# A change to a kernel

A Trainium2 kernel in raw Bass. Each change is traced through the code before it is run; then its result is given, and at the end why.

## The inputs

From the reference program:

~~~python
D_MODEL = 2048
BATCH = 1
SEQ = 256
DEPTH = 2
CHUNK = 64
EXPAND = 2
D_INNER = EXPAND * D_MODEL
HEAD_DIM = 128
N_HEADS = D_INNER // HEAD_DIM
N_LEFT_CHUNKS = 8
BAND = (N_LEFT_CHUNKS + 1) * CHUNK
REL_CLIP = 256
N_REL = 2 * REL_CLIP + 1
Q_BLOCK = 128
N_A_LAYERS = DEPTH // 2
N_B_LAYERS = DEPTH - N_A_LAYERS
EPS = 1e-6
NEG_INF = -1e30
N_META = 16
D_MIX = D_MODEL
CONV_W = D_MIX // 4
CONV_K = 31
HEAD_DIM_2 = 64
N_HEADS_2 = (D_MIX // 2) // HEAD_DIM_2
N_KV = 4
GROUP = N_HEADS_2 // N_KV
ATT_W = N_HEADS_2 * HEAD_DIM_2
KV_W = N_KV * HEAD_DIM_2
WINDOW = 128
BLOCK = 128
ROT_DIM = HEAD_DIM_2 // 4
ROPE_THETA = 500000.0
LRU_W = D_MIX // 4
LRU_HEADS = 8
LRU_HEAD_DIM = LRU_W // LRU_HEADS
LRU_CONV_K = 4
LRU_C = 8.0
IN_WIDTHS = (CONV_W, CONV_W, CONV_W,
             ATT_W, KV_W, KV_W, ATT_W,
             LRU_W, LRU_W)
IN_TOTAL = sum(IN_WIDTHS)
OUT_IN = CONV_W + ATT_W + LRU_W
LN_EPS = 1e-5
DEEPNORM_ALPHA = (2.0 * DEPTH) ** 0.25
NEG_INF_2 = -1e30
def setup_inputs(seed=0):
    out = dict(first_inputs(seed))
    for name, value in second_inputs(seed + 1).items():
        if name != "x":
            out[name + "_2"] = value
    return out
def setup_inputs(seed=0):
    import zlib
    import numpy as np
    out = dict(_drawn_inputs(seed))
    spreads = {}
    factors = {'a_norm': 8.0,
     'a_rel_bias': 8.0,
     'kv_norm': 8.0,
     'f_w': 2.912,
     'b_norm': 8.0,
     'final_norm': 2.888,
     'ln_in_g_2': 2.863,
     'conv_dw_b_2': 8.0,
     'conv_ln_g_2': 52.633,
     'conv_ln_b_2': 52.553,
     'conv_pw_b_2': 38.531,
     'attn_sinks_2': 48.367,
     'lru_conv_b_2': 8.0,
     'lru_ba_2': 200.0,
     'lru_bx_2': 64.0,
     'ln_in_b_2': 4.008}
    for name, (base, spread) in spreads.items():
        noise = np.random.default_rng([zlib.crc32(name.encode()), seed]).standard_normal(out[name].shape)
        drawn = base * np.exp(spread * noise) if base else spread * noise
        out[name] = __import__('jax').numpy.asarray(drawn.astype(out[name].dtype))
    for name, factor in factors.items():
        out[name] = (out[name] * factor).astype(out[name].dtype)
    return out
~~~

## The kernel

This version passes the check below. Parts that the changes do not touch are left out, as marked.

~~~python
from contextlib import ExitStack
import concourse.bass as bass
from concourse import mybir
import itertools
import numpy as np
F32 = mybir.dt.float32
F32R = mybir.dt.float32r
ALU = mybir.AluOpType
ACT = mybir.ActivationFunctionType
AX_X = mybir.AxisListType.X
P = 128
D = 2048
KT = D // P
S = 256
META = 16
T = S + META
# ... lines 17 to 20 left out
PIECES = 4
PK = KT // PIECES
# ... lines 23 to 26 left out
LN_EPS = 1e-5
# ... lines 28 to 35 left out
DEPTH = 2
HD = 64
# ... lines 38 to 42 left out
CT = 4
# ... lines 44 to 50 left out
U_K, U_V, U_Q, U_PAIR, U_CGATE = 4, 5, 6, 10, 18
# ... lines 52 to 63 left out
CONV_D = CT * P
# ... lines 65 to 68 left out
RAW_T = T + 2
SIDE = KT * RAW_T
# ... lines 71 to 78 left out
    head = np.arange(P) % 2
# ... lines 80 to 89 left out
    half = ROT // 2
    inv = (np.float32(500000.0) ** (-np.arange(half, dtype=np.float32) / np.float32(half))).astype(np.float32)
    angle = np.arange(T, dtype=np.float32)[None, :] * inv[:, None]
    cos, sin = np.ones((P, T), np.float32), np.zeros((P, T), np.float32)
# ... lines 94 to 100 left out
    perm = np.zeros((P, P), np.float32)
# ... lines 102 to 120 left out
    def take(self, *shape):
        n = int(np.prod(shape))
        flat = self.tensor[:, self.at:self.at + n]
        self.at += n
        assert self.at <= self.tensor.shape[1], self.at
        if len(shape) == 1:
            return flat
        names = "abc"[:len(shape)]
        sizes = {x: s for x, s in zip(names, shape)}
        return flat.rearrange(f"p ({' '.join(names)}) -> p {' '.join(names)}", **sizes)
# ... lines 131 to 142 left out
def build_program(nc, io, const_at):
    with ExitStack() as ctx:
        def sb(name, shape, dt=F32):
            return ctx.enter_context(nc.sbuf_tensor(name, shape, dt))
        def sem(name):
            return ctx.enter_context(nc.semaphore(name))
# ... lines 149 to 153 left out
        scratch = sb("scratch", [P, 18680])
        consts = sb("consts", [P, 2 * P])
        gains = sb("gains", [P, len(VECTORS) * KT])
        proj = ctx.enter_context(nc.psum_tensor("proj", [P, 4, 512], F32))
        ps_s = ctx.enter_context(nc.psum_tensor("ps_s", [P, 2, 512], F32))
        ps_t = ctx.enter_context(nc.psum_tensor("ps_t", [P, 2, 512], F32))
        cum_dram = nc.dram_tensor("cumulative_log_forget", (HEADS, S), F32).ap()
        ident, ones = consts[:, 0:P], consts[:, P:2 * P]
# ... lines 162 to 173 left out
        bias = one.take(2, 384)
# ... lines 175 to 188 left out
        before = p_t.rearrange("p a b -> p (a b)")
# ... lines 190 to 200 left out
        val, glu, a_gates = slots[:, 0:4, :], slots[:, 4:8, :], slots[:, 0:8, :]
        c_gates = slots[:, 0:4, :]
        att = slots[:, 8:16, :]
        k_spread = slots[:, 16:20, :]
        lru_r, r_gates = slots[:, 20:24, :], slots[:, 24:28, :]
        lru_t = slots[:, 16:20, :]
        r_pad = two.take(CT, T + 3)
        c_pad = two.take(CT, T + TAPS - 1)
        lru_i, lru_a = r_pad[:, :, 3:3 + T], c_pad[:, :, TAPS - 1:TAPS - 1 + T]
        v_all = two.take(2, KV_HEADS * HD)
        ptm = two.take(T)
        two.at = 10752
        mask_2 = two.take(2 * META + 3 * P)
        cos, sin = two.take(T), two.take(T)
        perm = two.take(P)
        spread = two.take(4, P)
        twice, head_of = two.take(4 * META), two.take(2)
        conv = two.take(CT, T)
        v_meta = two.take(KV_HEADS, P)
        temp0 = two.at
        s2 = two.take(146 + T, 2)
        pt2 = two.take(2, 384)
        sm_even = two.take(META + 1, 2)
        turn_t = two.take(2, T)
        v_turned_meta = turn_t.rearrange("p a b -> p (a b)")[:, 0:KV_HEADS * HD]
        rc = two.take(CT, T)
        c_mu, c_mean, c_rstd = turn_t[:, 0, :], turn_t[:, 1, :], turn_t[:, 0, :]
# ... lines 228 to 234 left out
        sinks = two.take(DEPTH, HEADS_2)
        vecs = two.take(DEPTH, VEC_ROWS)
        tap_columns = two.take(DEPTH, TAPS * CT)
        lru_c8 = two.take(2, DEPTH, CT)
        small = two.take(4, DEPTH, CT)
        half_ln = two.take(DEPTH, 2, CT)
        neg_max = two.take(3, 2)
        sums_2 = two.take(3, 2)
# ... lines 243 to 245 left out
        conv_sq = two.take(2, T)
        sms = [sm_even, two.take(META + 1, 2)]
# ... lines 248 to 263 left out
        sides = [operand[:, n * SIDE:(n + 1) * SIDE].rearrange("p (k n) -> p k n", n=RAW_T) for n in range(4)]
# ... lines 265 to 267 left out
        gate_tanh_of = [a_gates[:, 4:8, :], tanh_2[0], tanh_2[0], tanh_2[1], tanh_2[0]]
        conv_squares = lru_a
# ... lines 270 to 274 left out
        proj_free = sem("proj_free")
# ... lines 276 to 368 left out
        q_rotated = sem("q_rotated")
        sinks_in = sem("sinks_in")
        scores_2_done = sem("scores_2_done")
        neg_max_ready = sem("neg_max_ready")
        exp_2_done = sem("exp_2_done")
        recip_2_ready = sem("recip_2_ready")
# ... lines 375 to 378 left out
        ptm_ready = sem("ptm_ready")
        o_2_done = sem("o_2_done")
        o_2_taken = sem("o_2_taken")
        c_summed = sem("c_summed")
        c_mu_ready = sem("c_mu_ready")
        c_centred = sem("c_centred")
        c_squared = sem("c_squared")
        c_sq_summed = sem("c_sq_summed")
        c_mean_ready = sem("c_mean_ready")
        c_root_ready = sem("c_root_ready")
        c_scaled = sem("c_scaled")
        c_affine = sem("c_affine")
        gate_tanh = sem("gate_tanh")
        gate_used = sem("gate_used")
        y_ready = sem("y_ready")
        y_ready_pool = sem("y_ready_pool")
        y_hi_ready = sem("y_hi_ready")
# ... lines 396 to 431 left out
        SHIFT_BANKS = (((1, ps_t[:, 0, :]), (2, ps_t[:, 1, :]), (3, ps_s[:, 0, :])),
# ... lines 433 to 536 left out
        def _(pool):
# ... lines 538 to 563 left out
            pool.memset(c_pad[:, :, 0:TAPS - 1], 0.0).then_inc(pads_ready, 1)
            for l in range(DEPTH):
                pool.wait_ge(lru_gates, l + 1)
                pool.wait_ge(rc_tap, 4 * l + 4)
# ... lines 568 to 574 stand in the diff
            act.sem_inc(o_2_taken, 1)
            def split_hi(unit, s):
# ... lines 577 to 579 left out
                act.activation(w_hi[:, s], w_raw[:, s], ACT.Copy).then_inc(hi_ready, 1)
# ... lines 581 to 749 left out
            def hi(count):
                for _ in range(count):
# ... lines 752 to 755 left out
                    act.activation(w_hi[:, s], w_raw[:, s], ACT.Copy).then_inc(hi_ready, 1)
            for l in range(DEPTH):
                p0 = PIECE_2 + LAYER_PIECES * l
# ... lines 759 to 775 stand in the diff
                def take_raw(unit):
                    dst = k_raw if unit == U_K else v_raw if unit == U_V else slots[:, 2 * unit:2 * unit + 2, :]
                    take(unit, dst, 0.5 if unit < 4 else 1.0, raw_sides[:, unit])
                def square(c):
# ... lines 780 to 782 left out
                    act.activation(ln_sq[min(c, 1)], x_res[:, 4 * c:4 * c + 4, :], ACT.Square).then_inc(ln_squared, 1)
                def affine(c):
                    act.wait_ge(ln_scaled, 4 * l + c + 1)
                    for k in range(4 * c, 4 * c + 4):
                        m = act.activation(x_res[:, k, :], x_res[:, k, :], ACT.Identity, scale=gain_in[:, k:k + 1],
                                           bias=shift_in[:, k:k + 1])
# ... lines 789 to 855 left out
# ... lines 856 to 877 stand in the diff
                    act.wait_ge(neg_max_ready, n + 1)
# ... lines 879 to 915 stand in the diff
                    unit = U_PAIR + i
                    hi(1)
                    if i >= 1:
# ... lines 919 to 931 stand in the diff
# ... lines 932 to 934 left out
                    if i == 2:
                        w = VEC["lru_conv_w"]
                        for t in range(CT):
                            b = VEC["lru_conv_b"] + t
                            m = act.activation(rc[:, t, :], r_pad[:, t, 0:T], ACT.Identity, scale=vec[:, w + t:w + t + 1],
                                               bias=vec[:, b:b + 1])
# ... lines 941 to 947 stand in the diff
                        for t in range(CT):
# ... lines 949 to 952 left out
                            banks = (ps_s, proj[:, 2 * ((o0 + 17) % 2):2 * ((o0 + 17) % 2) + 2], ps_t, ps_s)[t]
# ... lines 954 to 961 left out
                    if i == 7:
# ... lines 963 to 973 left out
                        gate_tanhs(2, a_gates[:, 0:4, :])
                    hi(1)
# ... lines 976 to 986 stand in the diff
                copy_turned(7)
                copy_turned_meta(7)
                gate_tanhs(3, a_gates[:, 4:8, :])
# ... lines 990 to 1009 stand in the diff
                gate_tanhs(4, conv)
                hi(1)
# ... lines 1012 to 1018 stand in the diff
                act.wait_ge(proj_free, o0 + U_CGATE + 1 + 3)
                gate_tanhs(5, c_gates)
# ... lines 1021 to 1023 left out
                for half in range(2):
                    act.wait_ge(pieces_used, p0 + N_PW + half + 1 + PIECES)
                    banks = (ps_t, ps_s)[half]
# ... lines 1027 to 1033 stand in the diff
                    act.wait_ge(y_ready, 4 * l + 3 + half)
                    hi_of(conv[:, 2 * half:2 * half + 2, :], slice(12 + 2 * half, 14 + 2 * half))
# ... lines 1036 to 1040 left out
                def chunk_stats(j):
# ... lines 1042 to 1045 left out
                    for t in range(2):
                        m = act.activation(conv_sq[:, t, 0:UNIT_N].rearrange("p (k f) -> p k f", k=2), z[:, t], ACT.Copy,
                                           accum_out=chunk_sum[:, t, j:j + 1])
# ... lines 1049 to 1087 left out
        def _(pe):
# ... lines 1089 to 1253 left out
            def products(out, s, kk, cols, hi, lo, first, last):
                pe.matmul(out, w_hi[:, s, kk, cols], hi, start=first, stop=False)
                pe.matmul(out, w_hi[:, s, kk, cols], lo, start=False, stop=False)
                return pe.matmul(out, w_lo[:, s, kk, cols], hi, start=False, stop=last)
            next_piece = itertools.count(PIECE_2)
            def next_split():
# ... lines 1260 to 1285 stand in the diff
                        pe.wait_ge(gain_summed, OUT_N + 1)
                    pe.wait_ge(ln_summable, OUT_N * l + 1)
                    pe.matmul(ps_s[:, 0, 0:T], ones, ln_sums[:, 0, :], start=True, stop=False)
                    pe.matmul(ps_s[:, 0, 0:T], ones, ln_sums[:, 1, :], start=False, stop=True).then_inc(ln_summed, 1)
                def square_sums():
                    pe.wait_ge(squares_added, 3 * l + 3)
                    for k in range(4):
                        m = pe.matmul(ps_s[:, 1, 0:T], ones, ln_sq[0][:, k, :], start=k == 0, stop=k == 3)
# ... lines 1294 to 1308 stand in the diff
                    pe.wait_ge(kv_ready, 2 * l + 1)
# ... lines 1310 to 1328 left out
                def exchange_queries(r, banks):
                    pe.wait_ge(proj_free, o0 + U_Q + r + 3)
                    if r == 0:
                        pe.wait_ge(v_all_ready, 3 * l + 3)
# ... lines 1333 to 1339 stand in the diff
                    pieces(U_Q, norm, (chunk,))
                    if chunk == 1:
# ... lines 1342 to 1357 left out
                def score(i):
                    pe.wait_ge(q_rotated, 4 * l + (3 if i == 0 else 4))
# ... lines 1360 to 1362 left out
                    q = [att[HD * h:HD * h + HD, i, :] for h in range(2)]
                    k = [k_spread[HD * h:HD * h + HD, i // 2, :] for h in range(2)]
# ... lines 1365 to 1373 stand in the diff
                    pe.wait_ge(o_2_taken, PAIRS_2 * l + i + 1)
# ... lines 1375 to 1380 left out
                    pe.transpose(ps_t[0:2 * META, 0, 3 * P:4 * P], s2[:, 0:META, :].rearrange("p c h -> p (c h)"), ident)
# ... lines 1382 to 1387 stand in the diff
                                 sms[i % 2][0:META, 0:META, :].rearrange("p c h -> p (c h)"), ident[0:META, 0:META]).then_inc(small_turned, 1)
                def head_values(i):
                    pe.wait_ge(pt2_ready, PAIRS_2 * l + i + 1)
# ... lines 1391 to 1397 stand in the diff
                                  skip_group_check=True)
# ... lines 1399 to 1402 left out
                def recurrent_gates():
# ... lines 1404 to 1408 left out
                    for t in range(CT):
                        banks = (ps_s, proj[:, other:other + 2], ps_t, ps_s)[t]
                        if t == 2:
                            pe.wait_ge(o_2_taken, PAIRS_2 * l + 7)
# ... lines 1413 to 1416 left out
                                         y[0][:, 8 + t, 0:T], y[1][:, 8 + t, 0:T], True, True)
# ... lines 1418 to 1430 stand in the diff
                    if i == 7:
# ... lines 1432 to 1450 stand in the diff
                pieces(U_CGATE, norm, (1,), halfway=lambda: turn_meta_probabilities(7))
# ... lines 1452 to 1454 left out
                def token_pieces(output, groups):
                    bank = 2 * ((o0 + output) % 2)
# ... lines 1457 to 1487 left out
                pe.wait_ge(c_mean_ready, l + 1)
                pe.wait_ge(o_2_taken, PAIRS_2 * l + 9)
                for banks in (ps_t, ps_s):
# ... lines 1491 to 1498 stand in the diff
                project(O_OUT, (3,))
# ... lines 1500 to 1541 left out
        def _(dve):
# ... lines 1543 to 1568 left out
            def refine(rstd, mean, spare):
                step(dve.tensor_tensor(spare, mean, rstd, ALU.mult))
                step(dve.scalar_tensor_tensor(spare, spare, -0.5, rstd, ALU.mult, ALU.mult))
                return dve.scalar_tensor_tensor(rstd, spare, 1.5, rstd, ALU.add, ALU.mult)
# ... lines 1573 to 1735 left out
            for phase in phases:
# ... lines 1737 to 1817 left out
                out_update(j, 1, last=True)
# ... lines 1819 to 1825 stand in the diff
                    p = next(next_lo)
                    s = p % PIECES
                    dve.wait_ge(hi_ready, p + 1)
                    dve.tensor_tensor(w_lo[:, s], w_raw[:, s], w_hi[:, s].bitcast(F32), ALU.subtract).then_inc(pieces_split, 1)
            TAPS_DURING = (3, 3, 2, 3, 4, 3, 3, 3, 3, 3, 0)
            for l in range(DEPTH):
                p0 = PIECE_2 + LAYER_PIECES * l
# ... lines 1833 to 1838 stand in the diff
# ... lines 1839 to 1843 left out
                    else:
                        chunk = x_res[:, 4 * c:4 * c + 4, :]
# ... lines 1846 to 1852 left out
                def scale(c):
                    chunk = x_res[:, 4 * c:4 * c + 4, :]
# ... lines 1855 to 1965 left out
                def rotate_queries(r, banks):
                    dve.wait_ge(q_turned, 4 * l + r + 1)
                    if r:
# ... lines 1969 to 1986 stand in the diff
# ... lines 1987 to 1989 left out
                dve.scalar_tensor_tensor(c_pad[:, :, TAPS - 1:TAPS - 1 + T], glu, 1.0, val, ALU.add, ALU.mult).then_inc(conv_in, 1)
# ... lines 1991 to 2016 left out
                def score_maxima(i):
                    n = PAIRS_2 * l + i
                    dve.wait_ge(scores_2_done, n + 1)
                    by_head = s2.rearrange("p c h -> p h c")
# ... lines 2021 to 2035 stand in the diff
                    for t in range(CT):
# ... lines 2037 to 2050 stand in the diff
                    if i == 0:
                        rotate_queries(3, ps_t)
                    score_maxima(i)
                    taps_now = TAPS_DURING[3 + i]
# ... lines 2055 to 2073 stand in the diff
                    add_taps(max(0, taps_now - 1))
                    if i == 5:
                        silu_of(1, r_gates, r_gates)
# ... lines 2077 to 2083 stand in the diff
                dve.wait_ge(lru_root, l + 1)
                dve.wait_ge(lru_ix, l + 1)
# ... lines 2086 to 2102 stand in the diff
                y_lo_of(4, lru_t, slice(8, 12))
                lo(1)
                y_lo_of(5, conv, slice(12, 16))
                if l + 1 < DEPTH:
                    dve.tensor_scalar(raw_columns[:, :, 0], vec[:, 0:KT], -1.0, None, ALU.mult)
                    dve.tensor_copy(raw_columns[:, :, 1], vec[:, KT:2 * KT]).then_inc(raw_parts, 1)
# ... lines 2109 to 2113 left out
                lo(1)
# ... lines 2115 to 2121 stand in the diff
                lo(3)
                def mixed(j):
                    output = o0 + O_OUT + j
                    bank = 2 * (output % 2)
                    dve.wait_ge(pieces_used, p0 + last_out_piece(j) + 1 + PIECES)
                    dve.wait_ge(proj_free, output + 2)
# ... lines 2128 to 2134 left out
                def mixed_rows(j):
                    output = o0 + O_OUT + j
                    bank = 2 * (output % 2)
# ... lines 2138 to 2250 left out
    rows = [inputs[name + "_2"].reshape(DEPTH, -1, P) for name in LAYER_VECTORS]
# ... lines 2252 to 2261 left out
def kernel(**inputs):
# ... lines 2263 to 2268 left out
    io = {name: nc.dram_tensor(f"in_{name}_dram", a.shape, mybir.dt.from_np(a.dtype), kind="ExternalInput").ap()
          for name, a in arrays.items()}
    io["out"] = nc.dram_tensor("out_dram", (1, S, D), F32, kind="ExternalOutput").ap()
# ... lines 2272 to 2274 left out
~~~

## The check

Each version is built for the chip and then run in the instruction-level simulator with its race detector on. The run must end, and the outputs must be finite and agree with the reference within bounds. A version can fail by a data race, a semaphore race, a deadlock, NaN or inf, wrong values, a read of memory that it has not written, or a refusal by the build. The simulator fills memory that was never written with NaN and refuses most reads of bytes that still belong to an earlier tile.

## Change 1, to the kernel above

~~~diff
--- before.py
+++ after.py
@@ -568,7 +568,8 @@
                 pool.tensor_tensor(lru_i, lru_i, rc, ALU.mult).then_inc(lru_ix, 1)
                 pool.wait_ge(gate_used, 5 * l + 3)
                 pool.wait_ge(o_2_taken, PAIRS_2 * l + 9)
-                pool.tensor_tensor(att[:, 4:8, :], att[:, 4:8, :], a_gates[:, 4:8, :], ALU.mult).then_inc(y_ready_pool, 1)
+                live = slice(0 if l + 1 < DEPTH else META, T)
+                pool.tensor_tensor(att[:, 4:8, live], att[:, 4:8, live], a_gates[:, 4:8, live], ALU.mult).then_inc(y_ready_pool, 1)
         @block.scalar
         def _(act):
             act.sem_inc(s_added, 1)
@@ -759,17 +760,18 @@
                 o0 = OUTPUT_2 + LAYER_OUTPUTS * l
                 vec = vecs[:, l, :]
                 in_hi, y_hi = norms[l][0], ys[l][0]
+                live = slice(0 if l + 1 < DEPTH else META, T)
                 if l == 0:
                     gain_in, shift_in = (gains[:, VECTORS.index(v) * KT:(VECTORS.index(v) + 1) * KT]
                                          for v in ("ln_in_g_2", "ln_in_b_2"))
                 else:
                     gain_in, shift_in = vecs[:, l - 1, 0:KT], vecs[:, l - 1, KT:2 * KT]
-                def take(unit, dst, scale=1.0, sides=None):
+                def take(unit, dst, scale=1.0, sides=None, cols=slice(0, T)):
                     output = o0 + unit
                     act.wait_ge(pieces_used, p0 + last_piece(unit) + 1 + PIECES)
                     act.wait_ge(proj_free, output + 2)
                     banks = proj[:, 2 * (output % 2):2 * (output % 2) + 2, :]
-                    m = act.activation(dst, banks[:, :, 0:T], ACT.Copy, scale=scale)
+                    m = act.activation(dst[:, :, cols], banks[:, :, cols], ACT.Copy, scale=scale)
                     if sides is not None:
                         m = act.activation(sides, banks[:, :, T:RAW_T], ACT.Copy, scale=scale)
                     m.then_inc(proj_free, 1)
@@ -856,22 +858,24 @@
                 act.wait_ge(conv_in, l + 1)
                 for t in range(CT):
                     b = VEC["conv_dw_b"] + t
-                    m = act.activation(conv[:, t, :], c_pad[:, t, 0:T], ACT.Identity, scale=tap_columns[:, l, t:t + 1],
+                    m = act.activation(conv[:, t, live], c_pad[:, t, live], ACT.Identity, scale=tap_columns[:, l, t:t + 1],
                                        bias=vec[:, b:b + 1])
                 m.then_inc(conv_tap, 1)
-                take(U_Q, att[:, 0:2, :])
+                take(U_Q, att[:, 0:2, :], cols=live)
                 hi(1)
                 shift_kv(1, v_raw)
                 hi(3)
-                take(U_Q + 1, att[:, 2:4, :])
+                take(U_Q + 1, att[:, 2:4, :], cols=live)
                 for j in range(2, 4):
                     hi(4)
-                    take(U_Q + j, att[:, 2 * j:2 * j + 2, :])
+                    take(U_Q + j, att[:, 2 * j:2 * j + 2, :], cols=live)
                 def set_sinks(i):
                     head = 2 * i
-                    act.activation(s2[:, 144:146, :], sinks[:, l, head:head + 2].unsqueeze(1).to_broadcast([P, 2, 2]), ACT.Copy,
-                                   scale=-1.0)
-                    act.activation(sms[i % 2][0:META, META, :], sinks[0:META, l, head:head + 2], ACT.Copy, scale=-1.0).then_inc(sinks_in, 1)
+                    m = act.activation(s2[:, 144:146, :], sinks[:, l, head:head + 2].unsqueeze(1).to_broadcast([P, 2, 2]), ACT.Copy,
+                                       scale=-1.0)
+                    if l + 1 < DEPTH:
+                        m = act.activation(sms[i % 2][0:META, META, :], sinks[0:META, l, head:head + 2], ACT.Copy, scale=-1.0)
+                    m.then_inc(sinks_in, 1)
                 def exponentials(i):
                     n = PAIRS_2 * l + i
                     sm = sms[i % 2]
@@ -879,37 +883,44 @@
                     for h in range(2):
                         act.activation(s2[:, 0:145, h], s2[:, 0:145, h], ACT.Exp, bias=neg_max[:, 0, h:h + 1], scale=-1.0,
                                        accum_out=sums_2[:, 0, h:h + 1])
-                        act.activation(s2[:, 145:418, h], s2[:, 145:418, h], ACT.Exp, bias=neg_max[:, 1, h:h + 1], scale=-1.0,
-                                       accum_out=sums_2[:, 1, h:h + 1])
-                        m = act.activation(sm[0:META, :, h], sm[0:META, :, h], ACT.Exp, bias=neg_max[0:META, 2, h:h + 1], scale=-1.0,
-                                           accum_out=sums_2[0:META, 2, h:h + 1])
+                        m = act.activation(s2[:, 145:418, h], s2[:, 145:418, h], ACT.Exp, bias=neg_max[:, 1, h:h + 1], scale=-1.0,
+                                           accum_out=sums_2[:, 1, h:h + 1])
+                        if l + 1 < DEPTH:
+                            m = act.activation(sm[0:META, :, h], sm[0:META, :, h], ACT.Exp, bias=neg_max[0:META, 2, h:h + 1],
+                                               scale=-1.0, accum_out=sums_2[0:META, 2, h:h + 1])
                     m.then_inc(exp_2_done, 1)
                 def divide_by_sums(i):
                     sm = sms[i % 2]
                     act.wait_ge(recip_2_ready, PAIRS_2 * l + i + 1)
                     for h in range(2):
                         act.activation(s2[:, 0:144, h], s2[:, 0:144, h], ACT.Copy, scale=sums_2[:, 0, h:h + 1])
-                        act.activation(s2[:, 146:418, h], s2[:, 146:418, h], ACT.Copy, scale=sums_2[:, 1, h:h + 1])
-                        m = act.activation(sm[0:META, 0:META, h], sm[0:META, 0:META, h], ACT.Copy, scale=sums_2[0:META, 2, h:h + 1])
+                        m = act.activation(s2[:, 146:418, h], s2[:, 146:418, h], ACT.Copy, scale=sums_2[:, 1, h:h + 1])
+                        if l + 1 < DEPTH:
+                            m = act.activation(sm[0:META, 0:META, h], sm[0:META, 0:META, h], ACT.Copy, scale=sums_2[0:META, 2, h:h + 1])
                     m.then_inc(p_2_ready, 1)
-                conv_sums = proj[:, 2 * ((o0 + U_PAIR + 6) % 2) + 1, 0:T]
+                conv_sums = proj[:, 2 * ((o0 + U_PAIR + 6) % 2) + 1, live]
                 def copy_turned(i):
                     act.wait_ge(turned_2, PAIRS_2 * l + i + 1)
-                    act.activation(ptm[0:2 * META, META:T].rearrange("p (t n) -> p t n", t=2), ps_t[0:2 * META, :, 3 * P:4 * P], ACT.Copy)
+                    m = act.activation(ptm[0:2 * META, META:T].rearrange("p (t n) -> p t n", t=2), ps_t[0:2 * META, :, 3 * P:4 * P],
+                                       ACT.Copy)
+                    if l + 1 == DEPTH:
+                        m.then_inc(ptm_ready, 1)
                     act.activation(pt2, ps_t[:, :, 0:384], ACT.Copy).then_inc(pt2_ready, 1)
                 def copy_turned_meta(i):
+                    if l + 1 == DEPTH:
+                        return
                     act.wait_ge(small_turned, PAIRS_2 * l + i + 1)
                     act.activation(ptm[0:2 * META, 0:META], proj[0:2 * META, 2 * ((o0 + U_PAIR + i) % 2), 0:META], ACT.Copy)\
                        .then_inc(ptm_ready, 1)
                 def copy_head_outputs(i):
                     act.wait_ge(o_2_done, PAIRS_2 * l + i + 1)
-                    act.activation(att[:, i, :], ps_t[:, 0, 0:T], ACT.Copy).then_inc(o_2_taken, 1)
-                def hi_of(src, rows):
-                    act.activation(y_hi[:, rows, 0:T], src, ACT.Copy).then_inc(y_hi_ready, 1)
+                    act.activation(att[:, i, live], ps_t[:, 0, live], ACT.Copy).then_inc(o_2_taken, 1)
+                def hi_of(src, rows, cols=live):
+                    act.activation(y_hi[:, rows, cols], src[:, :, cols], ACT.Copy).then_inc(y_hi_ready, 1)
                 def gate_tanhs(count, src):
                     if count > 2:
                         act.wait_ge(gate_used, 5 * l + count - 1 - (count > 3))
-                    act.activation(gate_tanh_of[count - 1], src, ACT.Tanh).then_inc(gate_tanh, 1)
+                    act.activation(gate_tanh_of[count - 1][:, :, live], src[:, :, live], ACT.Tanh).then_inc(gate_tanh, 1)
                 act.wait_ge(v_turned, l + 1)
                 set_sinks(0)
                 for i in range(PAIRS_2):
@@ -919,13 +930,13 @@
                         copy_turned(i - 1)
                     if i == 7:
                         act.wait_ge(c_summed, l + 1)
-                        act.activation(c_mu, conv_sums, ACT.Copy, scale=1.0 / CONV_D).then_inc(c_mu_ready, 1)
+                        act.activation(c_mu[:, live], conv_sums, ACT.Copy, scale=1.0 / CONV_D).then_inc(c_mu_ready, 1)
                     if i >= 1:
                         copy_turned_meta(i - 1)
                     exponentials(i)
                     if i == 7:
                         act.wait_ge(c_centred, l + 1)
-                        act.activation(conv_squares, conv, ACT.Square).then_inc(c_squared, 1)
+                        act.activation(conv_squares[:, :, live], conv[:, :, live], ACT.Square).then_inc(c_squared, 1)
                     hi(1)
                     if i >= 1:
                         copy_head_outputs(i - 1)
@@ -941,7 +952,7 @@
                         m.then_inc(rc_tap, 1)
                     if i == 5:
                         act.wait_ge(rc_tap, 4 * l + 4)
-                        hi_of(rc, slice(8, 12))
+                        hi_of(rc, slice(8, 12), slice(0, T))
                     hi(1)
                     if i == 6:
                         act.wait_ge(rc_tap, 4 * l + 4)
@@ -976,11 +987,11 @@
                     if i < 2:
                         take(unit, r_pad[:, 2 * i:2 * i + 2, 3:3 + T])
                     elif i < 4:
-                        take(unit, r_gates[:, 2 * i - 4:2 * i - 2, :], 0.5)
+                        take(unit, r_gates[:, 2 * i - 4:2 * i - 2, :], 0.5, cols=live)
                     else:
                         if i == 6:
                             act.wait_ge(gate_used, 5 * l + 1)
-                        take(unit, a_gates[:, 2 * i - 8:2 * i - 6, :], 0.5)
+                        take(unit, a_gates[:, 2 * i - 8:2 * i - 6, :], 0.5, cols=live)
                     if i == 4:
                         gate_tanhs(1, r_gates)
                 hi(1)
@@ -990,20 +1001,20 @@
                 act.wait_ge(lru_v_ready, l + 1)
                 act.activation(lru_r, lru_r, ACT.Sqrt).then_inc(lru_root, 1)
                 act.wait_ge(c_mean_ready, l + 1)
-                act.activation(c_rstd, c_mean, ACT.Sqrt).then_inc(c_root_ready, 1)
+                act.activation(c_rstd[:, live], c_mean[:, live], ACT.Sqrt).then_inc(c_root_ready, 1)
                 hi(1)
                 act.wait_ge(y_ready, 4 * l + 1)
                 hi_of(att[:, 0:4, :], slice(0, 4))
                 hi(1)
                 copy_head_outputs(7)
                 hi(1)
-                take(U_CGATE, c_gates[:, 0:2, :], 0.5)
+                take(U_CGATE, c_gates[:, 0:2, :], 0.5, cols=live)
                 act.wait_ge(y_ready_pool, l + 1)
                 hi_of(att[:, 4:8, :], slice(4, 8))
                 hi(1)
                 act.wait_ge(c_scaled, l + 1)
                 for t in range(CT):
-                    m = act.activation(conv[:, t, :], conv[:, t, :], ACT.Identity, scale=half_ln[:, l, 0, t:t + 1],
+                    m = act.activation(conv[:, t, live], conv[:, t, live], ACT.Identity, scale=half_ln[:, l, 0, t:t + 1],
                                        bias=half_ln[:, l, 1, t:t + 1])
                 m.then_inc(c_affine, 1)
                 act.wait_ge(c_affine, l + 1)
@@ -1012,7 +1023,7 @@
                 act.wait_ge(y_ready, 4 * l + 2)
                 hi_of(lru_t, slice(8, 12))
                 hi(1)
-                take(U_CGATE + 1, c_gates[:, 2:4, :], 0.5)
+                take(U_CGATE + 1, c_gates[:, 2:4, :], 0.5, cols=live)
                 act.wait_ge(gate_used, 5 * l + 4)
                 hi_of(conv, slice(12, 16))
                 hi(3)
@@ -1027,7 +1038,7 @@
                     for e in range(2):
                         t = 2 * half + e
                         b = VEC["conv_pw_b"] + t
-                        m = act.activation(conv[:, t, :], banks[:, e, 0:T], ACT.Identity, bias=vec[:, b:b + 1])
+                        m = act.activation(conv[:, t, live], banks[:, e, live], ACT.Identity, bias=vec[:, b:b + 1])
                     m.then_inc(pw_taken, 1)
                     hi(1)
                 for half in range(2):
@@ -1260,26 +1271,27 @@
                 p = next(next_piece)
                 pe.wait_ge(pieces_split, p + 1 + PIECES)
                 return p % PIECES
-            def multiply_piece(banks, operand_2, chunk, first, last, width=T, halfway=None):
+            def multiply_piece(banks, operand_2, chunk, first, last, cols, halfway=None):
                 s = next_split()
                 for kk in range(PK):
                     if kk == PK // 2 and halfway is not None:
                         halfway()
                     k = chunk * PK + kk
                     for t in range(2):
-                        m = products(banks[:, t, 0:width], s, kk, slice(t * P, (t + 1) * P), operand_2[0][:, k, 0:width],
-                                     operand_2[1][:, k, 0:width], first and kk == 0, last and kk == PK - 1)
+                        m = products(banks[:, t, cols], s, kk, slice(t * P, (t + 1) * P), operand_2[0][:, k, cols],
+                                     operand_2[1][:, k, cols], first and kk == 0, last and kk == PK - 1)
                 m.then_inc(pieces_used, 1)
             for l in range(DEPTH):
                 o0 = OUTPUT_2 + LAYER_OUTPUTS * l
                 raw, norm, y = raws[l], norms[l], ys[l]
-                conv_sums = proj[:, 2 * ((o0 + U_PAIR + 6) % 2) + 1, 0:T]
-                def pieces(output, operand_2, chunks, width=T, halfway=None):
+                live = slice(0 if l + 1 < DEPTH else META, T)
+                conv_sums = proj[:, 2 * ((o0 + U_PAIR + 6) % 2) + 1, live]
+                def pieces(output, operand_2, chunks, cols=live, halfway=None):
                     bank = 2 * ((o0 + output) % 2)
                     for chunk in chunks:
                         if chunk == 0:
                             pe.wait_ge(proj_free, o0 + output + 1)
-                        multiply_piece(proj[:, bank:bank + 2], operand_2, chunk, chunk == 0, chunk == PIECES - 1, width, halfway)
+                        multiply_piece(proj[:, bank:bank + 2], operand_2, chunk, chunk == 0, chunk == PIECES - 1, cols, halfway)
                 def mean_sums():
                     if l == 0:
                         norm_sum(2, 24)
@@ -1294,15 +1306,15 @@
                     m.then_inc(squares_summed, 1)
                 for chunk in range(PIECES):
                     pe.wait_ge(raw_split, OUT_N * l + 2 * chunk + 2)
-                    pieces(0, raw, (chunk,), RAW_T)
+                    pieces(0, raw, (chunk,), slice(0, RAW_T))
                     if chunk == 1:
                         mean_sums()
-                pieces(1, raw, (0, 1, 2, 3), RAW_T)
-                pieces(2, raw, (0, 1, 2), RAW_T)
+                pieces(1, raw, (0, 1, 2, 3), slice(0, RAW_T))
+                pieces(2, raw, (0, 1, 2), slice(0, RAW_T))
                 square_sums()
-                pieces(2, raw, (3,), RAW_T)
+                pieces(2, raw, (3,), slice(0, RAW_T))
                 for unit in range(3, RAW_UNITS):
-                    pieces(unit, raw, (0, 1, 2, 3), RAW_T)
+                    pieces(unit, raw, (0, 1, 2, 3), slice(0, RAW_T))
                 if l == 0:
                     pe.wait_ge(consts_2_in, 16 * 7)
                 def spread_keys(r):
@@ -1333,7 +1345,7 @@
                     if r >= 2:
                         pe.wait_ge(q_rotated, 4 * l + r - 1)
                     for e in range(2):
-                        m = pe.matmul(banks[:, e, 0:T], perm, att[:, 2 * r + e, :], start=True, stop=True)
+                        m = pe.matmul(banks[:, e, live], perm, att[:, 2 * r + e, live], start=True, stop=True)
                     m.then_inc(q_turned, 1)
                 for chunk in range(PIECES):
                     pe.wait_ge(in_split, 4 * l + chunk + 1)
@@ -1365,9 +1377,10 @@
                     for h in range(2):
                         pe.matmul(ps_s[:, h, 144:416], q[h][:, META + P:T], k[h], start=True, stop=True)
                     for h in range(2):
-                        pe.matmul(ps_s[:, h, 0:144], q[h][:, META:META + P], k[h][:, 0:META + P], start=True, stop=True)
-                    for h in range(2):
-                        m = pe.matmul(ps_s[0:META, h, 416:432], q[h][:, 0:META], k[h][:, 0:META], start=True, stop=True)
+                        m = pe.matmul(ps_s[:, h, 0:144], q[h][:, META:META + P], k[h][:, 0:META + P], start=True, stop=True)
+                    if l + 1 < DEPTH:
+                        for h in range(2):
+                            m = pe.matmul(ps_s[0:META, h, 416:432], q[h][:, 0:META], k[h][:, 0:META], start=True, stop=True)
                     m.then_inc(scores_2_done, 1)
                 def turn_probabilities(i):
                     pe.wait_ge(p_2_ready, PAIRS_2 * l + i + 1)
@@ -1382,6 +1395,8 @@
                     m = pe.transpose(ps_t[0:2 * META, 1, 3 * P:4 * P], s2[:, 146:162, :].rearrange("p c h -> p (c h)"), ident)
                     m.then_inc(turned_2, 1)
                 def turn_meta_probabilities(i):
+                    if l + 1 == DEPTH:
+                        return
                     output = U_PAIR + i
                     pe.wait_ge(proj_free, o0 + output + 3)
                     pe.transpose(proj[0:2 * META, 2 * ((o0 + output) % 2), 0:META],
@@ -1391,7 +1406,7 @@
                     pe.wait_ge(ptm_ready, PAIRS_2 * l + i + 1)
                     values_of = slice(HD * (i // 2), HD * (i // 2) + HD)
                     out = [ps_t[HD * h:HD * h + HD, 0, :] for h in range(2)]
-                    pe.matmul(ps_t[:, 0, 0:T], v_meta[0:2 * META, i // 2, :], ptm[0:2 * META, :], start=True, stop=False,
+                    pe.matmul(ps_t[:, 0, live], v_meta[0:2 * META, i // 2, :], ptm[0:2 * META, live], start=True, stop=False,
                               skip_group_check=True)
                     for h in range(2):
                         pe.matmul(out[h][:, META:T], v_all[:, 0, values_of], pt2[:, h, 0:2 * P], start=False, stop=False,
@@ -1418,13 +1433,14 @@
                         m.then_inc(lru_done if t < 3 else pieces_used, 1)
                 for i in range(PAIRS_2):
                     unit = U_PAIR + i
+                    cols = live if i >= 2 else slice(0, T)
                     if i == 7:
                         pe.wait_ge(lru_taken, CT * l + 2)
-                    pieces(unit, norm, (0,))
+                    pieces(unit, norm, (0,), cols)
                     if i == 0:
                         exchange_queries(3, ps_t)
                         score(0)
-                        pieces(unit, norm, (1, 2, 3))
+                        pieces(unit, norm, (1, 2, 3), cols)
                         continue
                     turn_probabilities(i - 1)
                     score(i)
@@ -1432,19 +1448,19 @@
                         pe.wait_ge(conv_tap, TAPS * (l + 1))
                         pe.wait_ge(proj_free, o0 + unit - 1 + 3)
                         for t in range(CT):
-                            m = pe.matmul(conv_sums, ones, conv[:, t, :], start=t == 0, stop=t == CT - 1)
+                            m = pe.matmul(conv_sums, ones, conv[:, t, live], start=t == 0, stop=t == CT - 1)
                         m.then_inc(c_summed, 1)
-                    pieces(unit, norm, (1,), halfway=lambda: turn_meta_probabilities(i - 1))
+                    pieces(unit, norm, (1,), cols, halfway=lambda: turn_meta_probabilities(i - 1))
                     head_values(i - 1)
-                    pieces(unit, norm, (2,))
+                    pieces(unit, norm, (2,), cols)
                     if i == 6:
                         recurrent_gates()
                     if i == 7:
                         pe.wait_ge(c_squared, l + 1)
                         for t in range(CT):
-                            m = pe.matmul(conv_sums, ones, conv_squares[:, t, :], start=t == 0, stop=t == CT - 1)
+                            m = pe.matmul(conv_sums, ones, conv_squares[:, t, live], start=t == 0, stop=t == CT - 1)
                         m.then_inc(c_sq_summed, 1)
-                    pieces(unit, norm, (3,))
+                    pieces(unit, norm, (3,), cols)
                 pe.wait_ge(c_mean_ready, l + 1)
                 pieces(U_CGATE, norm, (0,))
                 turn_probabilities(7)
@@ -1491,8 +1507,8 @@
                     s = next_split()
                     for e in range(2):
                         for kk in range(CT):
-                            m = products(banks[:, e, 0:T], s, kk, slice(e * P, (e + 1) * P), y[0][:, 12 + kk, 0:T],
-                                         y[1][:, 12 + kk, 0:T], kk == 0, kk == CT - 1)
+                            m = products(banks[:, e, live], s, kk, slice(e * P, (e + 1) * P), y[0][:, 12 + kk, live],
+                                         y[1][:, 12 + kk, live], kk == 0, kk == CT - 1)
                     m.then_inc(pieces_used, 1)
                 project(O_OUT + 1, (0, 1, 2))
                 pe.wait_ge(y_split, 7 * l + 7)
@@ -1819,7 +1835,7 @@
             dve.wait_ge(squared, 24)
             dve.tensor_tensor(sumsq, sumsq, squares, ALU.add).then_inc(sumsq_ready, 1)
             def over(row, n):
-                return row.unsqueeze(1).to_broadcast([P, n, T])
+                return row.unsqueeze(1).to_broadcast([P, n, row.shape[-1]])
             next_lo = itertools.count(PIECE_2 + PIECES)
             def lo(count):
                 for _ in range(count):
@@ -1833,6 +1849,7 @@
                 o0 = OUTPUT_2 + LAYER_OUTPUTS * l
                 vec = vecs[:, l, :]
                 (in_hi, in_lo), (y_hi, y_lo) = norms[l], ys[l]
+                live = slice(0 if l + 1 < DEPTH else META, T)
                 def centre(c):
                     if l == 0:
                         if c == 0:
@@ -1969,18 +1986,19 @@
                         dve.wait_ge(q_rotated, 4 * l + r)
                     else:
                         dve.wait_ge(k_spread_ready, KV_HEADS * l + KV_HEADS)
-                    q = att[:, 2 * r:2 * r + 2, :]
-                    dve.scalar_tensor_tensor(q, q, HD ** -0.5, over(cos, 2), ALU.mult, ALU.mult)
-                    step(dve.scalar_tensor_tensor(turn_t, banks[:, :, 0:T], HD ** -0.5, over(sin, 2), ALU.mult, ALU.mult))
-                    dve.tensor_tensor(q, q, turn_t, ALU.add).then_inc(q_rotated, 1)
+                    q = att[:, 2 * r:2 * r + 2, live]
+                    dve.scalar_tensor_tensor(q, q, HD ** -0.5, over(cos[:, live], 2), ALU.mult, ALU.mult)
+                    step(dve.scalar_tensor_tensor(turn_t[:, :, live], banks[:, :, live], HD ** -0.5, over(sin[:, live], 2),
+                                                  ALU.mult, ALU.mult))
+                    dve.tensor_tensor(q, q, turn_t[:, :, live], ALU.add).then_inc(q_rotated, 1)
                 taps_done = [1]
                 def add_taps(count):
                     for tap in range(taps_done[0], taps_done[0] + count):
                         dve.wait_ge(conv_tap, TAPS * l + tap)
                         for t in range(CT):
-                            m = dve.scalar_tensor_tensor(conv[:, t, :], c_pad[:, t, tap:tap + T],
+                            m = dve.scalar_tensor_tensor(conv[:, t, live], c_pad[:, t, live.start + tap:T + tap],
                                                          tap_columns[:, l, CT * tap + t:CT * tap + t + 1],
-                                                         conv[:, t, :], ALU.mult, ALU.add)
+                                                         conv[:, t, live], ALU.mult, ALU.add)
                         m.then_inc(conv_tap, 1)
                     taps_done[0] += count
                 lo(1)
@@ -2021,15 +2039,19 @@
                     meta_by_head = sms[i % 2][0:META].rearrange("p c h -> p h c")
                     dve.tensor_tensor(by_head[:, :, 0:144], mask_2[:, 0:144].unsqueeze(1).to_broadcast([P, 2, 144]),
                                       ps_s[:, :, 0:144], ALU.subtract)
-                    dve.tensor_tensor(by_head[:, :, 146:418], mask_2[:, 144:416].unsqueeze(1).to_broadcast([P, 2, T]),
-                                      ps_s[:, :, 144:416], ALU.subtract)
-                    step(dve.tensor_tensor(meta_by_head[:, :, 0:META],
-                                           mask_2[0:META, META:2 * META].unsqueeze(1).to_broadcast([META, 2, META]),
-                                           ps_s[0:META, :, 416:432], ALU.subtract))
+                    m = dve.tensor_tensor(by_head[:, :, 146:418], mask_2[:, 144:416].unsqueeze(1).to_broadcast([P, 2, T]),
+                                          ps_s[:, :, 144:416], ALU.subtract)
+                    if l + 1 < DEPTH:
+                        m = dve.tensor_tensor(meta_by_head[:, :, 0:META],
+                                              mask_2[0:META, META:2 * META].unsqueeze(1).to_broadcast([META, 2, META]),
+                                              ps_s[0:META, :, 416:432], ALU.subtract)
+                    step(m)
                     dve.wait_ge(sinks_in, n + 1)
                     dve.tensor_reduce(neg_max[:, 0, :], by_head[:, :, 0:145], AX_X, ALU.min)
-                    dve.tensor_reduce(neg_max[:, 1, :], by_head[:, :, 145:418], AX_X, ALU.min)
-                    dve.tensor_reduce(neg_max[0:META, 2, :], meta_by_head, AX_X, ALU.min).then_inc(neg_max_ready, 1)
+                    m = dve.tensor_reduce(neg_max[:, 1, :], by_head[:, :, 145:418], AX_X, ALU.min)
+                    if l + 1 < DEPTH:
+                        m = dve.tensor_reduce(neg_max[0:META, 2, :], meta_by_head, AX_X, ALU.min)
+                    m.then_inc(neg_max_ready, 1)
                 def recurrent_taps(tap):
                     w = VEC["lru_conv_w"] + CT * tap
                     dve.wait_ge(rc_tap, 4 * l + tap)
@@ -2037,14 +2059,14 @@
                         m = dve.scalar_tensor_tensor(rc[:, t, :], r_pad[:, t, tap:tap + T], vec[:, w + t:w + t + 1], rc[:, t, :],
                                                      ALU.mult, ALU.add)
                     m.then_inc(rc_tap, 1)
-                def y_lo_of(count, src, rows):
+                def y_lo_of(count, src, rows, cols=live):
                     dve.wait_ge(y_hi_ready, 7 * l + count)
-                    return dve.tensor_tensor(y_lo[:, rows, 0:T], src, y_hi[:, rows, 0:T].bitcast(F32), ALU.subtract)\
+                    return dve.tensor_tensor(y_lo[:, rows, cols], src[:, :, cols], y_hi[:, rows, cols].bitcast(F32), ALU.subtract)\
                               .then_inc(y_split, 1)
-                conv_sums = proj[:, 2 * ((o0 + U_PAIR + 6) % 2) + 1, 0:T]
+                conv_sums = proj[:, 2 * ((o0 + U_PAIR + 6) % 2) + 1, live]
                 def silu_of(count, dst, half):
                     dve.wait_ge(gate_tanh, 5 * l + count)
-                    dve.scalar_tensor_tensor(dst, gate_tanh_of[count - 1], 1.0, half, ALU.add, ALU.mult).then_inc(gate_used, 1)
+                    dve.scalar_tensor_tensor(dst[:, :, live], gate_tanh_of[count - 1][:, :, live], 1.0, half[:, :, live], ALU.add, ALU.mult).then_inc(gate_used, 1)
                     dve.wait_ge(gate_used, 5 * l + count)
                 for i in range(PAIRS_2):
                     lo(1)
@@ -2055,19 +2077,21 @@
                     add_taps(min(1, taps_now))
                     if i == 7:
                         dve.wait_ge(c_mu_ready, l + 1)
-                        dve.tensor_tensor(conv, conv, over(c_mu, CT), ALU.subtract).then_inc(c_centred, 1)
+                        dve.tensor_tensor(conv[:, :, live], conv[:, :, live], over(c_mu[:, live], CT), ALU.subtract).then_inc(c_centred, 1)
                     dve.wait_ge(exp_2_done, PAIRS_2 * l + i + 1)
-                    dve.reciprocal(sums_2[:, 0:2, :], sums_2[:, 0:2, :])
-                    dve.reciprocal(sums_2[0:META, 2, :], sums_2[0:META, 2, :]).then_inc(recip_2_ready, 1)
+                    m = dve.reciprocal(sums_2[:, 0:2, :], sums_2[:, 0:2, :])
+                    if l + 1 < DEPTH:
+                        m = dve.reciprocal(sums_2[0:META, 2, :], sums_2[0:META, 2, :])
+                    m.then_inc(recip_2_ready, 1)
                     lo(1)
                     if 2 <= i < 5:
                         recurrent_taps(i - 1)
                     if i == 5:
-                        y_lo_of(1, rc, slice(8, 12))
+                        y_lo_of(1, rc, slice(8, 12), slice(0, T))
                     lo(1)
                     if i == 7:
                         dve.wait_ge(c_sq_summed, l + 1)
-                        dve.tensor_scalar(c_mean, conv_sums, 1.0 / CONV_D, LN_EPS, ALU.mult, ALU.add).then_inc(c_mean_ready, 1)
+                        dve.tensor_scalar(c_mean[:, live], conv_sums, 1.0 / CONV_D, LN_EPS, ALU.mult, ALU.add).then_inc(c_mean_ready, 1)
                         dve.wait_ge(lru_exp, l + 1)
                         step(dve.tensor_tensor(lru_r, lru_a, lru_a, ALU.mult))
                         dve.scalar_tensor_tensor(lru_r, lru_r, 1.0, lru_t, ALU.add, ALU.mult).then_inc(lru_v_ready, 1)
@@ -2077,7 +2101,7 @@
                     lo(2 if i == 6 else 1)
                     if i == 7:
                         silu_of(2, a_gates[:, 0:4, :], a_gates[:, 0:4, :])
-                        dve.tensor_tensor(att[:, 0:4, :], att[:, 0:4, :], a_gates[:, 0:4, :], ALU.mult).then_inc(y_ready, 1)
+                        dve.tensor_tensor(att[:, 0:4, live], att[:, 0:4, live], a_gates[:, 0:4, live], ALU.mult).then_inc(y_ready, 1)
                 assert taps_done[0] == TAPS, taps_done
                 lo(1)
                 silu_of(3, a_gates[:, 4:8, :], a_gates[:, 4:8, :])
@@ -2086,17 +2110,17 @@
                 step(dve.tensor_tensor(lru_r, lru_r, lru_i, ALU.mult))
                 lo(1)
                 dve.wait_ge(c_root_ready, l + 1)
-                step(dve.reciprocal(c_rstd, c_rstd))
-                step(refine(c_rstd, c_mean, conv_sq[:, 0, :]))
-                lo(1)
-                dve.tensor_tensor(conv, conv, over(c_rstd, CT), ALU.mult).then_inc(c_scaled, 1)
+                step(dve.reciprocal(c_rstd[:, live], c_rstd[:, live]))
+                step(refine(c_rstd[:, live], c_mean[:, live], conv_sq[:, 0, live]))
+                lo(1)
+                dve.tensor_tensor(conv[:, :, live], conv[:, :, live], over(c_rstd[:, live], CT), ALU.mult).then_inc(c_scaled, 1)
                 y_lo_of(2, att[:, 0:4, :], slice(0, 4))
                 lo(1)
                 for t in range(CT):
                     m = dve.tensor_tensor_scan(lru_t[:, t, :], lru_a[:, t, :], lru_r[:, t, :], 0.0, ALU.mult, ALU.add)
                 lo(1)
                 step(m)
-                dve.tensor_tensor(lru_t, lru_t, r_gates, ALU.mult).then_inc(y_ready, 1)
+                dve.tensor_tensor(lru_t[:, :, live], lru_t[:, :, live], r_gates[:, :, live], ALU.mult).then_inc(y_ready, 1)
                 y_lo_of(3, att[:, 4:8, :], slice(4, 8))
                 lo(1)
                 silu_of(4, conv, conv)
@@ -2115,7 +2139,7 @@
                 for half in range(2):
                     rows = slice(2 * half, 2 * half + 2)
                     dve.wait_ge(pw_taken, 2 * l + half + 1)
-                    dve.tensor_tensor(conv[:, rows, :], conv[:, rows, :], c_gates[:, rows, :], ALU.mult).then_inc(y_ready, 1)
+                    dve.tensor_tensor(conv[:, rows, live], conv[:, rows, live], c_gates[:, rows, live], ALU.mult).then_inc(y_ready, 1)
                     lo(1)
                 for half in range(2):
                     y_lo_of(6 + half, conv[:, 2 * half:2 * half + 2, :], slice(12 + 2 * half, 14 + 2 * half))
~~~

### Trace

Step 1. Inventory, in diff order.
- Pool: `att[:, 4:8]` times `a_gates[:, 4:8]` narrows to `live`, 0:272 for l=0 and 16:272 for l=1.
- ACT: `take` gains `cols`; conv tap 0, U_Q takes, sinks, exponentials, divides, `conv_sums`, ptm copies, head outputs, `hi_of`, tanhs, c_mu, squares, root, affine and pointwise copies narrow. Meta-query work goes in l=1, and `ptm_ready` moves to `copy_turned`.
- PE: `multiply_piece` and `pieces` take `cols`; raw units use `slice(0, RAW_T)`; query turn, scores, small transpose, head values, sums and pointwise products narrow.
- DVE: `over` uses the row width; rotation, taps, maxima, `y_lo_of`, `silu_of`, centring, reciprocals, mean, refine and products narrow.

Step 2. Projection widths. U_Q=6, and units 0 to 5 pass `slice(0, RAW_T)`, so K, V, val and glu keep all 274 columns, and `take_raw` keeps the default 0:272 plus sides. In l=1, units 6 to 9 write `proj[:, t, 16:272]` with start on kk 0 of chunk 0, and `take(..., cols=live)` reads the same columns. Units 10 and 11 use `cols = live if i >= 2 else slice(0, T)` and `take(unit, r_pad[...3:3+T])` with the full default, so they agree. Units 12 to 17 are live on both sides, as are 18 and 19. No take reads a column its group skipped.

Step 3. Does anything needing history lose the meta tokens? The conv reads `c_pad`, filled full width by the unchanged `glu`/`val` line. Tap 0 reads `c_pad[:, t, 16:272]` into conv 16:272. Tap 30 reads 46:302, the padded width is 272+30=302, and each operand is 256 wide. Output token n still reads n+tap. The recurrence keeps full `rc`, `hi_of(rc, ..., slice(0, T))` and `y_lo_of(1, ..., slice(0, T))`, matching `y[0][:, 8 + t, 0:T]`. The scan is full and only its gating narrows. History is intact.

Step 4. Attention in l=1. Scores use `q[h][:, META+P:T]` and `q[h][:, META:META+P]`, all inside 16:272 of att, which the take and rotation write. The final meta pair is gone, and `m` is now the 0:144 matmul for h=1, last on a queue whose matmuls complete in order, so `scores_2_done` covers all four. On DVE `step(m)` follows the 146:418 subtract; maxima rows 0 and 1 are what the remaining exponentials read. `sinks_in` rests on the s2 copy, with one increment per pair. Exponentials, divides and reciprocals each increment once on their last instruction; ACT and DVE are strict FIFO. `sums_2` row 2 and `sms` have no l=1 reader left in the printed lines.

Step 5. `ptm_ready`. For l=1, i=0, PE waits for 8+0+1=9. Layer 0 gave 8 through `copy_turned_meta`; `copy_turned(0)` gives the ninth, a middle i=4 needs 13 and i=7 needs 16, all given once. That copy writes `ptm[0:32, 16:272]` and PE reads `ptm[0:32, live]`. Is ptm overwritten early? `copy_turned(i)` follows `copy_head_outputs(i-1)`, which waits on `o_2_done`, so PE has read it. `pt2_ready` follows both ps_t reads, so the write to ps_t bank 0 cannot meet ACT there.

Step 6. PSUM bits in head values. The first matmul has start=True on `ps_t[:, 0, 16:272]`, clearing the bank's bits and setting those columns; the printed accumulation goes to `out[h][:, META:T]`, the same columns. ACT copies only `ps_t[:, 0, live]`. The Trainium skill's PSUM page says start clears bits over a whole bank and overwrites its output, so no stale add arises. Lines 1399 to 1402 are left out.

Step 7. Removed waits. `turn_meta_probabilities` held `pe.wait_ge(proj_free, o0 + output + 3)`. Who relied on it? At i=6 `recurrent_gates` writes `proj[:, other:other+2]`; ACT reads these as `(o0 + 17) % 2`, unit 15's parity. The early return drops the wait that take(15) finished. Lines 1404 to 1408 are left out, so another order is sought. Before `recurrent_gates`, PE runs `head_values(5)`, waiting on `pt2_ready` 8l+6, set by `copy_turned(5)` in ACT's iteration 6. Take(15) stands at the end of ACT's iteration 5, earlier on the same FIFO. That closes it without the lost wait.
For `conv_sums`, unit 16's odd bank at i=7, the explicit `proj_free` wait `o0 + unit - 1 + 3` remains. Unit 18 in that bank comes after `c_mean_ready`. Ordinary pieces keep `o0 + output + 1`, and take(output-2) brings the count to exactly that.

Step 8. Removed `small_turned` increments and its wait. The printed waiter returns early in the same layer. A left-out waiter expecting sixteen would hang; none is printed. The ACT wait also delayed exponentials(i), but these have `neg_max_ready`, which follows `scores_2_done(i)`, itself after PE's transposes of i-1. DVE overwriting s2 for i is ordered by that same semaphore. ps_s rewriting for i follows `p_2_ready(i-1)`, after DVE's reads.

Step 9. Normalization in the conv branch. Sums write `conv_sums` 16:272; ACT writes `c_mu[:, live]`; DVE broadcasts `over(c_mu[:, live], CT)` as [128,4,256] against conv live. For the old callers `over` returns T when the row is T wide. Squares go to `conv_squares[:, :, live]` and are read live. `c_mean`, `c_rstd` and `conv_sq[:, 0, live]` are all 256 wide in refine. Affine, tanh 4, silu 4 and `hi_of(conv)` are live, and pointwise products read `y[..][:, 12 + kk, live]`. Banks, copies and the c_gates product match.

Step 10. Does the final output need y columns 0:16 in l=1? The output is (1, 256, D), and tokens are 16:272. `token_pieces` and `mixed_rows` are partly left out; a full-width read there would meet older data. y rows 8:12 columns 0:16 hold rc data, and the other rows' earlier contents cannot be seen. The printed result shape needs no such token.

Step 11. Names and operands. `live` is set in each of the Pool, ACT, PE and DVE layer loops before use; defaults such as `cols=live` are evaluated anew per layer. `src[:, :, cols]` gets three-dimensional att, rc, lru_t, conv. The `tanh_2` buffers come from left-out lines but are paired with [P,4,T] operands. A 16-column offset is 64 bytes, element aligned for fp32. Pool touches SBUF only. Both printed `multiply_piece` and `pieces` call styles fit the new signatures; no printed call keeps `width`.

Step 12. Weighing. No printed line gives a fault. The riskiest access is `recurrent_gates` writing unit 15's banks in layer 1 without the wait of the small transpose; `pt2_ready` in `head_values(5)`, after take(15) on ACT, closes it. The residual doubt is in left-out readers of `small_turned`, y and `multiply_piece`. The forecast is that the version passes.

Verdict before the run: it passes the check (chance of passing: 87 in 100).

### Result

The version failed with a data race.

~~~text
RaceCondition: Single-core race (core 0)
READ(scratch) without proper synchronization with prior op WRITE(scratch) which is Activation instruction #1781, but this READ is only synchronized with Activation instructions through #1780.
Prior Instruction I-3721 : ACT Activation wait:S[proj_free]>=191 out=[dt.float32@scratch_set+1648:[[18680, 128], [272, 2], [1, 256]]] in=[dt.float32@proj_set+1040:[[2048, 128], [512, 2], [1, 256]], 0, 0.5, 0] func=ActivationFunctionType.Copy  update:S[proj_free]++1
Current Instruction I-3729 : ACT Activation wait:S[gate_used]>=7 out=[dt.float32@scratch_set+16216:[[18680, 128], [272, 4], [1, 256]]] in=[dt.float32@scratch_set+1104:[[18680, 128], [272, 4], [1, 256]], 0, 1, 0] func=ActivationFunctionType.Tanh  update:S[gate_tanh]++1
~~~

## Trying a fix

The message names two ACT instructions. I-3721 writes scratch from 1648, which is 6 * 272 + 16: `take(unit, ...)` at i = 7, unit 17, columns `live`, after `proj_free` 191 = o0 + 17 + 2. I-3729 reads four rows from 1104, which is 4 * 272 + 16: `gate_tanhs(3, a_gates[:, 4:8, :])`, whose wait is 5 + 3 - 1 = 7. Before the change `copy_turned_meta(7)` waited on `small_turned`, which PE raised after `proj_free` o0 + 17 + 3. The early returns under `if l + 1 == DEPTH:` drop that chain. `turned_2` does not replace it: piece 0 of `U_CGATE` waits only for o0 + 19, the take of unit 16. ACT must know the take of unit 17 complete before the tanh, and observing 192 shows this. A direct wait supplies it without restoring the meta work. Gate tanhs 1 and 2 follow later takes that wait for their inputs; tanh 5 has its own wait.

~~~diff
--- before.py
+++ after.py
@@ -998,4 +998,5 @@
                 copy_turned(7)
                 copy_turned_meta(7)
+                act.wait_ge(proj_free, o0 + U_PAIR + 7 + 3)
                 gate_tanhs(3, a_gates[:, 4:8, :])
                 act.wait_ge(lru_v_ready, l + 1)
~~~

The take of unit 17 raises `proj_free` to o0 + 20 itself, earlier on ACT, so the added wait covers exactly the write in the message and cannot deadlock. In layer 0 it repeats an order already held. `gate_tanh` then carries it to the silu on DVE. The remaining risk is a fault hidden behind this one, likely in left-out output lines that read columns 0:16 of y. That risk is moderate. Chance of passing: 84 in 100.

The patched version passed the check.

The run confirms that the wait closes the reported race and that no second fault hid behind it; the patched version was not run on a chip. The patch cures the fault and gives up only the chance to start that tanh before its last input is written; in layer 0 it repeats an order already held. At i=2 the tap over `r_pad` loses the same protection in layer 1. The check reports no race there, but some of the lines that could order it are left out, so what orders it is not shown here.

## Why change 1 failed

The rule, from the message, is that queue order on ACT does not order a read after a write. Before the change the `small_turned` round trip ordered the pair. The Trainium skill's VectorE page agrees in kind: it reports stale same-engine reads, including a ScalarE accumulator result used as `scale`. Here other activations stand between the pair, so harm on a chip is unclear.

The trace in hindsight. Step 8 went wrong. It listed the removed ACT wait on `small_turned`, but asked only about `exponentials(i)` ("The ACT wait also delayed exponentials(i)") and about s2 and ps_s. It never looked past the loop, where `copy_turned_meta(7)` is followed directly by `gate_tanhs(3, a_gates[:, 4:8, :])`. Step 7 saw the dropped `proj_free` wait, but followed it only to PE's reuse of the PSUM banks, and not to ACT's reads of what the takes write.

Step 7's close for i=6, "earlier on the same FIFO", is not the fault. There PE waits for an increment that a later ACT instruction makes on completion, and the kernel relies on the same cover wherever only the last of several activations increments. The tanh has no such wait on an increment made at or after take 17. The patched version leaves the place at i=6 unchanged, and the check does not object to it.

Step 9 called tanh 4 live but checked widths only, and no step examined who orders the tanh inputs. Step 12 was therefore wrong to say "No printed line gives a fault" and to name `recurrent_gates` as the riskiest access: the lines that decide the fault are printed.

To carry over. When a change skips a cross-engine round trip in one layer, list every later access, on the same engine or on another, that the skipped waits ordered after an earlier conflicting one, past the end of the loop too, and recount the semaphore value still guaranteed there.
